# A change to a kernel

A Trainium2 kernel in raw Bass. Each change is traced through the code before it is run; then its result is given, and at the end why.

## The inputs

From the reference program:

~~~python
D_MODEL = 1024
BATCH = 1
SEQ = 512
DEPTH = 4
N_MIXERS = 3
EXPAND = 2
D_INNER = EXPAND * D_MODEL
POOL_WINDOWS = (2, 4, 8, 16)
N_POOL_GROUPS = len(POOL_WINDOWS)
POOL_GROUP = D_INNER // N_POOL_GROUPS
CONV_WIDTH = 3
N_HEADS = 16
QK_NOPE_DIM = 128
QK_ROPE_DIM = 64
V_HEAD_DIM = D_INNER // N_HEADS
Q_LORA_RANK = 384
KV_LORA_RANK = 256
MLA_IN_DIM = Q_LORA_RANK + KV_LORA_RANK + QK_ROPE_DIM + D_INNER
ATTN_SCALE = (QK_NOPE_DIM + QK_ROPE_DIM) ** -0.5
ROPE_BASE = 10000.0
Q_BLOCK = 128
NORM_EPS = 1e-6
MAX_POS_OFFSET = 1024
N_POOL = (DEPTH + 2) // 3
N_CONV = (DEPTH + 1) // 3
N_MLA = DEPTH // 3
DEPTH_2 = 1
HEAD_DIM = 64
SWA_HEADS = 4
SWA_KV_HEADS = 2
SWA_WINDOW = 128
SWA_BLOCK = 128
MOBA_HEADS = 4
MOBA_BLOCK = 256
MOBA_TOPK = 3
MOBA_QCHUNK = 64
DN_HEADS = 4
DN_HEAD_DIM = 128
DN_CONV = 4
DN_CHUNK = 64
D_FF = 2816
FFN_CONV = 3
NEG_INF = -1e30
SWA_Q = SWA_HEADS * HEAD_DIM
SWA_KV = SWA_KV_HEADS * HEAD_DIM
MOBA_W = MOBA_HEADS * HEAD_DIM
def setup_inputs(seed=0):
    out = dict(first_inputs(seed))
    for name, value in second_inputs(seed + 1).items():
        if name != "x":
            out[name + "_2"] = value
    return out
def setup_inputs(seed=0):
    import zlib
    import numpy as np
    out = dict(_drawn_inputs(seed))
    spreads = {}
    factors = {'mla_norm': 8.0,
     'mla_q_norm': 8.0,
     'mla_kv_norm': 8.0,
     'swa_sinks_2': 64.0,
     'ffn_conv_b_2': 3.436}
    for name, (base, spread) in spreads.items():
        noise = np.random.default_rng([zlib.crc32(name.encode()), seed]).standard_normal(out[name].shape)
        drawn = base * np.exp(spread * noise) if base else spread * noise
        out[name] = __import__('jax').numpy.asarray(drawn.astype(out[name].dtype))
    for name, factor in factors.items():
        out[name] = (out[name] * factor).astype(out[name].dtype)
    return out
~~~

## The kernel

This version passes the check below. Parts that the changes do not touch are left out, as marked.

~~~python
import concourse.bass as bass
import concourse.mybir as mybir
from contextlib import ExitStack
F32 = mybir.dt.float32
F32R = mybir.dt.float32r
I32 = mybir.dt.int32
ALU = mybir.AluOpType
ACT = mybir.ActivationFunctionType
AX = mybir.AxisListType
P = 128
S = 512
D = 1024
DI = 2048
DT = D // P
# ... lines 15 to 34 left out
BANKS = 4
# ... lines 36 to 93 left out
        self.made = 0
# ... lines 95 to 104 left out
CHUNKS = S // CHUNK
PAIRS = 2 * CHUNKS
# ... lines 107 to 113 left out
def mixer_steps():
# ... lines 115 to 128 left out
    act += each("nw") + [("avc", 0), ("avc", 1), ("ex", 0), ("oc", 0), ("avc", 2), ("avc", 3), ("ex", 1)]
# ... lines 130 to 133 left out
    def valued(k):
        if k >= 0:
            pe.append(("pv", k))
            act.append(("mc", k))
    for c in range(1, CHUNKS):
        a, b = 2 * c, 2 * c + 1
        pe += [("s", a), ("nv", c), ("s", b)]
        act += [("ex", a)]
# ... lines 142 to 145 left out
        act += [("ex", b)]
# ... lines 147 to 151 left out
    turned(PAIRS - 2)
    pe += [("ns", 2)]
    act += [("nr", 0), ("nr", 1), ("nl", 2)]
    valued(PAIRS - 3)
    act += [("nr", 2)]
    turned(PAIRS - 1)
    pe += [("ns", 3)]
    act += [("nl", 3)]
    valued(PAIRS - 2)
    act += [("nr", 3)]
    valued(PAIRS - 1)
    dve += [("rs", PAIRS - 1), "scaled"] + each("on")
# ... lines 164 to 184 left out
def program(nc, x_in, stream, params_in, consts_in, consts2_in, pos_in, out, phases):
    ctx = ExitStack()
    with ctx:
        def sb(name, shape, dt=F32, on=ctx):
            return on.enter_context(nc.sbuf_tensor(name, shape, dt))
        def sem(name):
            return ctx.enter_context(nc.semaphore(name))
# ... lines 192 to 281 left out
        mixed = sb("mixed", [P, DT, S], F32, over)
        kb, decay = mixed[:, 0:4, :], mixed[:, 4:8, :]
# ... lines 284 to 318 left out
        proj = ctx.enter_context(nc.psum_tensor("proj", [P, BANKS, S], F32))
        aux = ctx.enter_context(nc.psum_tensor("aux", [P, 4, S], F32))
# ... lines 321 to 333 left out
        stat_done = sem("stat_done")
        both_done = sem("both_done")
        std_done = sem("std_done")
        log_done = sem("log_done")
        prod_done = sem("prod_done")
        ah_done = sem("ah_done")
        al_done = sem("al_done")
        silu_done = sem("silu_done")
        gate_done = sem("gate_done")
        tap_done = sem("tap_done")
        x_done = sem("x_done")
        y_scaled, residual_made, residual_copied = sem("y_scaled"), sem("residual_made"), sem("residual_copied")
        pos_loaded = sem("pos_loaded")
        angle_done = sem("angle_done")
        cs_done = sem("cs_done")
        norm_done = sem("norm_done")
        lat_done = sem("lat_done")
        mul_done = sem("mul_done")
        lath_done = sem("lath_done")
        extra_done = sem("extra_done")
        scores_done = sem("scores_done")
        bias_done = sem("bias_done")
        exp_done = sem("exp_done")
        probs_done = sem("probs_done")
        turned = sem("turned")
        pt_done = sem("pt_done")
        pv_done = sem("pv_done")
        og_done = sem("og_done")
        up_done = sem("up_done")
        up_taken = sem("up_taken")
        v_taken = sem("v_taken")
        sums_done = sem("sums_done")
        probs2_done = sem("probs2_done")
        k_rope_in = sem("k_rope_in")
        k_rot_done = sem("k_rot_done")
        k_rope_hi, k_rope_lo = sem("k_rope_hi"), sem("k_rope_lo")
        q_rope_hi, q_rope_lo = sem("q_rope_hi"), sem("q_rope_lo")
        ready = sem("ready")
        dve_step = sem("dve_step")
        consts2_loaded = sem("consts2_loaded")
        conv_done = sem("conv_done")
        heads_in = sem("heads_in")
        pair_scaled = sem("pair_scaled")
        gated = sem("gated")
        x_scaled = sem("x_scaled")
        mix_pe, mix_dve, mix_act = sem("mix_pe"), sem("mix_dve"), sem("mix_act")
        PE_STEP, DVE_STEP, ACT_STEP = (Steps(names) for names in mixer_steps())
        def banks(i):
            return proj[:, i, :] if i < BANKS else aux[:, i - BANKS, :]
        def blocks_of(ap):
            return ap.rearrange("p (b k) -> p b k", k=P)
        def level(l):
            return consts2[:, l * CHUNK:l * CHUNK + CHUNK].unsqueeze(1).broadcast_to([P, 4, CHUNK])
        def head_bank(h, i):
            return (aux if i == 0 else proj)[:, h, :]
        def compact(ap):
            return ap[:, 0:4 * CHUNK].rearrange("p (b k) -> p b k", k=CHUNK)
        def decay_of(h):
            return compact(decay[:, h, :])
        def lower_of(h):
            return compact(kb[:, h, :])
        def within_of(h):
            return compact(kf[:, h, :])
        def pair_of(k):
            tl, qb = k // 4, k % 4
            first = max(qb - 1, 0) if tl < 2 else 0
# ... lines 400 to 405 stand in the diff
            return aux[:, 0, :] if blk % 2 else proj[:, SPARE_BANK, :]
        def update_bank(h):
            return proj[:, 2 + h, :] if h < 2 else aux[:, h - 2, :]
        def pair_heads(tl):
            return (tl, tl + 2) if tl < 2 else (2 * tl - 4, 2 * tl - 3)
        def bias_of(k, head):
            w = pair_of(k)[3]
            return bias_a[:, head, 2 * P - w:] if k < 8 else bias_b[:, head, 4 * P - w:]
        block = ctx.enter_context(nc.Block())
        def par(name, f):
            at = f + PARAMS[name]
            return params[:, bass.ds(at, 1)]
        def con(name, n=1, at=0):
            return consts[:, CONSTS[name] + at:CONSTS[name] + at + n]
        def split_after(n):
            return n + 1 < len(phases)
        def two_norms(n):
            return phases[n + 1] == "mixer"
        def up_bank(j):
            return proj[:, 2 + j % 2, :]
        def up_ready(eng, j, first):
            _, ends, held = UP_TILES[j]
            if ends is not None:
                eng.wait_ge(slot_free, first + ends + RING)
            else:
                eng.wait_ge(up_done, held)
        def up_free(eng, j):
            if j >= 2:
                before = [kind for kind, _, _ in UP_TILES[:j - 1]]
                of_v = before.count("v")
                if before[-1] == "v":
                    eng.wait_ge(v_taken, of_v)
                else:
                    eng.wait_ge(up_taken, len(before) - of_v)
        def score_banks(qb, w):
            return aux[:, 2 * (qb % 2):2 * (qb % 2) + 2, 0:w]
        def stat(kind, qb):
            at = 4 * kind + 2 * (qb % 2)
            return small[:, at:at + 2]
        MAXIMUM, BIAS, SUM, INVERSE = range(4)
        attention_unit = n_units(phases[:phases.index("mla")]) - RING + 2 * 22 if "mla" in phases else 0
        units = n_units(phases)
        assert units % RING in (0, 2)
        @block.sync
        def _(sp):
            sp.dma_start(x[:, 0, :], x_in[:, 0, :]).then_inc(x_loaded[0], 16)
            def load(i, pair):
                sp.wait_ge(stage_free, i * RING + (2 * pair + 2))
                sp.dma_start(w_stage[:, 2 * pair:2 * pair + 2, :], stream[i * 2 + pair, :, :].rearrange("p (u n) -> p u n", u=2)).then_inc(loaded[pair], 16)
            load(0, 0)
            load(0, 1)
            for h in (2, 3):
                sp.dma_start(x[:, 2 * h:2 * h + 2, :], x_in[:, 2 * h:2 * h + 2, :]).then_inc(x_loaded[h + 1], 16)
            with sp.Fori(1, units // RING) as i:
                load(i, 0)
                load(i, 1)
            if units % RING:
                load(units // RING, 0)
            if phases[-1] == "ffn":
                done = x_updates(phases)
                for first, last, copied, summed in STORES:
                    if copied:
                        sp.wait_ge(residual_copied, copied)
                    if summed:
                        sp.wait_ge(x_done, DT * (done - 1) + summed)
                    sp.dma_start(out[:, first:last, :], x[:, first:last, :]).then_inc(stored, 16)
# ... lines 472 to 477 left out
        def _(pool):
# ... lines 479 to 512 left out
            for k in range(PAIRS - 1):
# ... lines 514 to 519 left out
                if k % 4 == 3 or k == PAIRS - 2:
                    blk = min(k // 4, 3)
                    pool.wait_ge(mix_act, ACT_STEP["osq", blk])
                    pool.tensor_tensor(mixed[:, 4:8, blk * P:blk * P + P], mixed[:, 4:8, blk * P:blk * P + P],
# ... lines 524 to 526 left out
        def _(pe):
# ... lines 528 to 530 left out
            def products(bank, blocks, rhs, first_wait=None, hold=False):
                if bank is None:
                    o = aux[:, 0, :]
                else:
                    o = proj[:, bank, :]
                    pe.wait_ge(taken, tile.now(1))
                for b in range(blocks):
# ... lines 538 to 542 left out
                    cols = slice(b % 4 * P, b % 4 * P + P)
# ... lines 544 to 582 left out
            def stats_with_last_square():
                squares.up(DT)
                pe.wait_ge(ssum_done, squares.n - 1)
                pe.matmul(aux[:, 0, :], ones[:, :], ssum[:, :], start=True, stop=False).then_inc(ssum_done, 1)
                pe.wait_ge(sq_done, squares.n)
                pe.matmul(aux[:, 0, :], ones[:, :], sq[:, (squares.n - 1) % 2, :], start=False, stop=True).then_inc(stat_done, 1)
            def residual_sums():
                def residual(j):
                    if j >= 3:
                        pe.wait_ge(residual_copied, j - 2)
                    pe.matmul(aux[:, 1 + j % 3, :], con("ident", P), x[:, RESIDUAL_ON_PE[j], :], start=True, stop=False)
                for j in range(3):
                    residual(j)
                for j, f in enumerate(RESIDUAL_ON_PE):
# ... lines 597 to 599 left out
                    pe.matmul(aux[:, 1 + j % 3, :], con("ident", P), y[:, f, :], start=False, stop=True).then_inc(residual_made, 1)
            def stats():
                if two_sums[0]:
                    pe.wait_ge(both_done, 1)
                    pe.matmul(aux[:, 1, :], ones[:, :], ssum_gain[:, :], start=True, stop=True).then_inc(stat_done, 1)
                    squares.up(DT)
                pe.wait_ge(ssum_done, squares.up(DT))
                pe.matmul(aux[:, 0, :], ones[:, :], ssum[:, :], start=True, stop=True).then_inc(stat_done, 1)
            def latent_attention():
# ... lines 609 to 613 left out
                pe.matmul(aux[:, 0, :], ones[:, :], ssum[:, :], start=True, stop=True).then_inc(stat_done, 1)
                pe.wait_ge(norm_done, 2)
                pe.matmul(aux[:, 1, :], ones[:, :], sum_kv[:, :], start=True, stop=True).then_inc(stat_done, 1)
# ... lines 617 to 620 left out
                pe.matmul(aux[:, 2, :], con("swap", P), q_sin[:, :], start=True, stop=True).then_inc(extra_done, 1)
# ... lines 622 to 625 left out
                def up(stationary_blocks, latent, at=0):
# ... lines 627 to 633 left out
                    for b in range(stationary_blocks):
                        cols, k = slice((at + b) * P, (at + b + 1) * P), latent + b
# ... lines 636 to 651 left out
                def v_up(blk, last):
# ... lines 653 to 655 left out
                    o, toks = up_bank(j), slice(blk * P, blk * P + P)
# ... lines 657 to 667 left out
                def scores(p, qb):
# ... lines 669 to 674 left out
                    q = slice(qb * P, w)
# ... lines 676 to 681 left out
                def turn(p, qb):
                    for h in (1, 0):
                        pe.wait_ge(probs2_done if h else probs_done, 4 * p + qb + 1)
                        for kb in range(qb + 1):
                            keys = slice(kb * P, kb * P + P)
                            mm = pe.transpose(score_banks(qb, S)[:, h, keys], pr[:, qb % 2, h, keys], con("ident", P))
                    mm.then_inc(turned, 1)
                def values(p, qb):
# ... lines 690 to 696 left out
                    for h in range(2):
                        of_head = slice((2 * (p % 2) + h) * P, (2 * (p % 2) + h) * P + P)
                        for kb in range(qb + 1):
                            mm = pe.matmul(proj[:, h, qb * P:qb * P + P], v_heads[:, p // 2 % 2, kb, of_head],
                                           pt[:, qb % 2, h, kb * P:kb * P + P], start=(kb == 0), stop=(kb == qb))
                    mm.then_inc(pv_done, 1)
                def out_blocks(first, n):
                    o, slot = proj[:, tile.n % BANKS, :], unit.n % RING
                    for b in range(first, first + n):
# ... lines 706 to 709 left out
                        cols = slice(b % 4 * P, b % 4 * P + P)
# ... lines 711 to 772 left out
            def made(ins, name):
                ins.then_inc(mix_pe, 1)
                PE_STEP.next(name)
# ... lines 776 to 802 left out
            def delta_products():
# ... lines 804 to 807 left out
                for h in HEADS:
                    pe.wait_ge(heads_in, 12 + 2 * (h + 1))
                    pe.wait_ge(mix_act, ACT_STEP["sk", h])
# ... lines 811 to 813 left out
                pe.wait_ge(mix_act, ACT_STEP["sq", 3])
# ... lines 815 to 833 left out
                tiles(1)
                for h in HEADS:
                    pe.wait_ge(mix_act, ACT_STEP["edt", h])
                    made(per_block(h, 0, None, lambda blk: vf[:, h, blk * P:blk * P + P], turn=True), ("vt", h))
                tiles(1)
                for h in HEADS:
                    pe.wait_ge(mix_act, ACT_STEP["vb", h])
                    made(per_block(h, 0, None, lambda blk: kf[:, h, blk * P:blk * P + P], turn=True), ("kt", h))
                tiles(1)
                for h in HEADS:
                    pe.wait_ge(mix_act, ACT_STEP["kd", h])
                    made(per_chunk(h, 0, tokens_of(kf, h), tokens_of(kb, h)), ("g1", h))
                tiles(1)
                for h in HEADS:
                    pe.wait_ge(mix_dve, DVE_STEP["lt", h])
                    made(per_chunk(h, 0, tokens_of(kf, h), tokens_of(qf, h)), ("g2", h))
                tiles(1)
            def inverse():
                for h in HEADS:
                    pe.wait_ge(mix_dve, DVE_STEP["at", h])
                    made(per_chunk(h, 0, chunk_of(xt, h), ident_of), ("x1", h))
                pe.wait_ge(taken, tile.now() + BANKS)
                for h in HEADS:
                    made(spread_row(h, 1, 32 + h), ("bg2", h))
                for l in range(1, LEVELS):
                    for h in HEADS:
                        if l == 1:
                            pe.wait_ge(mix_act, ACT_STEP["xc", h])
                            pe.wait_ge(mix_dve, DVE_STEP["qd", h])
                        else:
                            pe.wait_ge(mix_dve, DVE_STEP[f"xt{l - 1}", h])
                        made(per_chunk(h, 1, chunk_of(e_mat, h), chunk_of(x_mat, h)), (f"y{l}", h))
                    for h in HEADS:
                        pe.wait_ge(mix_act, ACT_STEP[f"yc{l}", h])
                        mm = per_chunk(h, 0, chunk_of(y_mat, h), chunk_of(xt, h))
                        if l < LEVELS - 1:
                            mm = per_chunk(h, 1, chunk_of(xt, h), chunk_of(y_mat, h))
                        made(mm, (f"p{l}", h))
                attend(0)
                for half in range(2):
                    for first in (0, 2):
                        pair = ((first, CHUNK * half), (first + 1, CHUNK - CHUNK * half))
                        for h, r in pair:
                            if half:
                                pe.wait_ge(mix_pe, PE_STEP["wh", first + 1])
                            else:
                                pe.wait_ge(mix_dve, DVE_STEP[f"xt{LEVELS - 1}", h])
                        for blk in range(4):
                            for h, r in pair:
                                mm = pe.matmul(head_bank(h, 0)[:, blk * P + r:blk * P + r + CHUNK],
                                               blocks_of(vf[:, h, :])[r:r + CHUNK, blk, :], xt[r:r + CHUNK, h, blk, :],
                                               start=True, stop=True)
                                if blk == 3:
                                    made(mm, ("wt" if half else "wh", h))
                for h in HEADS:
                    if h >= 2:
                        pe.wait_ge(mix_act, ACT_STEP["nw", h - 2])
                    for blk in range(4):
                        for r in (0, CHUNK):
                            mm = pe.matmul(update_bank(h)[r:r + CHUNK, blk * P:blk * P + P], xt[r:r + CHUNK, h, blk, :],
                                           vbeta[r:r + CHUNK, h, blk, :], start=True, stop=True)
                    made(mm, ("u", h))
            def attend(k):
                _, qb, first, w = pair_of(k)
                tl = k // 4
                if k == 1:
# ... lines 900 to 905 stand in the diff
                    mm = pe.matmul(pair_scores(k)[:, t, :], q[:, qb * P:qb * P + P], keys[:, first:first + w],
                                   start=True, stop=True)
                made(mm, ("s", k))
            def new_values(c):
                r = CHUNK * (c % 2)
                toks = slice(c * CHUNK, c * CHUNK + CHUNK)
                pe.wait_ge(mix_dve, DVE_STEP["st", c - 1])
                for h in HEADS:
                    mm = pe.matmul(aux[r:r + CHUNK, 0, h * P:h * P + P], vf[:, h, toks], state[:, h, :],
                                   start=(h == 0), stop=True, skip_group_check=True)
                made(mm, ("nv", c))
            def output_and_update(c, last_value):
                blk, r = c // 2, CHUNK * (c % 2)
                toks = slice(c * CHUNK, c * CHUNK + CHUNK)
                if c:
                    pe.wait_ge(mix_act, ACT_STEP["oc", c - 1] if last_value < 0 else
                               max(ACT_STEP["oc", c - 1], ACT_STEP["mc", last_value]))
                    for h in HEADS:
                        pe.matmul(aux[:, 1, h * CHUNK:h * CHUNK + CHUNK], state[:, h, :], qf[:, h, toks],
                                  start=(h == 0), stop=False, skip_group_check=True)
                    pe.wait_ge(mix_dve, DVE_STEP["vn", c])
                else:
                    pe.wait_ge(mix_dve, DVE_STEP["uc", 3])
                def values_of(h):
                    return vnew[r:r + CHUNK, h * P:h * P + P] if c else vbeta[0:CHUNK, h, 0, :]
                for h in HEADS:
                    mm = pe.matmul(aux[:, 1, h * CHUNK:h * CHUNK + CHUNK], values_of(h), within_of(h)[r:r + CHUNK, blk, :],
                                   start=(c == 0 and h == 0), stop=True, skip_group_check=True)
                made(mm, ("o", c))
                if c < CHUNKS - 1:
                    for h in HEADS:
                        mm = pe.matmul(aux[:, 0, h * P:h * P + P], kdec[r:r + CHUNK, h, blk, :], values_of(h),
                                       start=(h == 0), stop=True, skip_group_check=True)
                    made(mm, ("su", c))
            def turn_values_in(blk):
                if blk < 2:
                    pe.wait_ge(mix_act, ACT_STEP["nw", 2 + blk])
                else:
                    pe.wait_ge(mix_act, ACT_STEP["avc", blk - 2])
                for i, v in enumerate((a_kv[:, 1, :], b_v[:, 0, :], b_v[:, 1, :])):
                    mm = pe.transpose(aux[:, 2 + blk % 2, i * P:i * P + P], v[:, blk * P:blk * P + P], con("ident", P))
                made(mm, ("av", blk))
            def turn(k):
                w = pair_of(k)[3]
                pe.wait_ge(mix_act, ACT_STEP["pc", k - 1] if k else ACT_STEP["avc", 3])
                if k < PAIRS - 1:
                    pe.wait_ge(pair_scaled, k + 1)
                else:
                    pe.wait_ge(mix_dve, DVE_STEP["scaled"])
                for t in range(2):
                    for kb_ in range(w // P):
                        mm = pe.transpose(aux[:, 2 + t, kb_ * P:kb_ * P + P],
                                          probs[:, k % 3, t, kb_ * P:kb_ * P + P], con("ident", P))
                made(mm, ("t", k))
            def values(k, outputs_read):
                if k < 0:
# ... lines 962 to 973 stand in the diff
                made(mm, ("pv", k))
            def output_sums(blk):
                pe.wait_ge(mix_act, ACT_STEP["osq", blk] if blk < 2 else max(ACT_STEP["osq", blk], ACT_STEP["nl", blk - 2]))
                made(pe.matmul(norm_bank(blk), ones[:, :], squares_of(blk), start=True, stop=True), ("ns", blk))
            def hybrid_mixer():
                project_in(14)
                delta_products()
                inverse()
                attend(1)
                turn_values_in(0)
                turn_values_in(1)
                output_and_update(0, -1)
                turn_values_in(2)
                turn_values_in(3)
                for c in range(1, CHUNKS):
                    a, b = 2 * c, 2 * c + 1
                    attend(a)
                    new_values(c)
                    attend(b)
                    turn(a - 2)
                    output_and_update(c, a - 4)
# ... lines 995 to 1001 stand in the diff
                pe.wait_ge(mix_act, ACT_STEP["ex", PAIRS - 1])
                assert (tile.n + TOGETHER) % BANKS == SPARE_BANK
                pe.wait_ge(taken, tile.now(TOGETHER))
                out_products(0)
                turn(PAIRS - 2)
                output_sums(2)
                out_products(1)
                values(PAIRS - 3, CHUNKS - 1)
                turn(PAIRS - 1)
                output_sums(3)
                values(PAIRS - 2, CHUNKS - 1)
                out_products(2)
                values(PAIRS - 1, CHUNKS - 1)
                for k in range(EARLY_OUT, DT):
                    out_products(k)
                tile.up(TOGETHER)
                pe.wait_ge(mix_act, ACT_STEP["nl", 2])
                for t in range(DT - TOGETHER):
                    products(tile.n % BANKS, DT, of_mixed)
                al.up(DT)
            def out_products(k):
                pe.wait_ge(al_done, al.n + k + 1)
                hi, lo = of_mixed(k)
                for t in range(TOGETHER):
                    b = k * TOGETHER + t
                    if b % 4 == 0:
                        pe.wait_ge(stage_free, unit.now(1 + RING))
                    o, slot, cols = proj[:, (tile.n + t) % BANKS, :], unit.n % RING, slice(b % 4 * P, b % 4 * P + P)
                    pe.matmul(o, w_hi[:, slot, cols], hi, start=(k == 0), stop=False)
                    pe.matmul(o, w_hi[:, slot, cols], lo, start=False, stop=False)
                    mm = pe.matmul(o, w_lo[:, slot, cols], hi, start=False, stop=(k == DT - 1))
                    if b % 4 == 3:
                        mm.then_inc(slot_free, 1)
                        unit.up()
            def together(tiles_of, first_wait, ks):
                pe.wait_ge(taken, tile.now(TOGETHER))
                for k in range(ks):
                    first_wait(k)
                    hi, lo = tiles_of(k)
                    for t in range(TOGETHER):
                        b = k * TOGETHER + t
                        if b % 4 == 0:
                            pe.wait_ge(stage_free, unit.now(1 + RING))
                        o, slot, cols = proj[:, (tile.n + t) % BANKS, :], unit.n % RING, slice(b % 4 * P, b % 4 * P + P)
                        pe.matmul(o, w_hi[:, slot, cols], hi, start=(k == 0), stop=False)
                        pe.matmul(o, w_hi[:, slot, cols], lo, start=False, stop=False)
                        mm = pe.matmul(o, w_lo[:, slot, cols], hi, start=False, stop=(k == ks - 1))
                        if b % 4 == 3:
                            mm.then_inc(slot_free, 1)
                            unit.up()
                tile.up(TOGETHER)
            pe.wait_ge(stage_free, RING)
            if phases[0] == "final":
                stats()
            for n, ph in enumerate(phases):
                if ph.startswith("pool"):
                    project_in(IT)
                    with Rolled(pe, 4, {unit: 12, tile: 8}) as g:
                        for t in range(4):
                            products(tile.n % BANKS, 8, of_x)
                        for t in range(4):
                            products(tile.n % BANKS, 4, lambda c: (act_h[:, g * 4 + (4 + c), :], act_l[:, g * 4 + (4 + c), :]),
                                     (lambda c: pe.wait_ge(al_done, al.n + IT)) if t == 0 else None)
                    project_out(IT, 4, al.n + IT)
                    al.up(2 * IT)
# ... lines 1067 to 1088 left out
        def _(act):
# ... lines 1090 to 1092 left out
            def his(n):
                for _ in range(n):
# ... lines 1095 to 1101 left out
                    act.activation(w_hi[:, u % RING, :], w_stage[:, u % RING, :], ACT.Copy).then_inc(hi_done, 1)
# ... lines 1103 to 1118 left out
            def deviation(ahead, twice=False):
                if ahead:
                    his(4)
                if twice:
                    stds.up()
                    act.wait_ge(stat_done, stds.n)
                    act.activation(std[:, :], aux[:, 1, :], ACT.Ln, bias=con("eps2"), scale=1.0 / D).then_inc(log_done, 1)
# ... lines 1126 to 1128 left out
                    act.activation(r_final[:, :], aux[:, 0, :], ACT.Ln, bias=con("eps"), scale=1.0 / D).then_inc(log_done, 1)
# ... lines 1130 to 1136 left out
                act.activation(std[:, :], aux[:, 0, :], ACT.Ln, bias=con("eps"), scale=1.0 / D).then_inc(log_done, 1)
# ... lines 1138 to 1147 left out
            def grouped_out_tiles_of_y():
                for t in range(DT):
# ... lines 1150 to 1152 left out
                    square(proj[:, tile.n % BANKS, :])
# ... lines 1154 to 1156 left out
            def out_tiles_of_y(per_tile):
                act.preload_act_table_set(LOG_AND_EXP)
                with Rolled(act, DT // 4, {unit: 4 * per_tile, tile: 4, sqs: 4}):
                    for t in range(4):
                        his(per_tile - 1)
                        act.wait_ge(slot_free, unit.now(1))
                        square(proj[:, tile.n % BANKS, :])
# ... lines 1164 to 1174 left out
            def operand(slot, wait, value):
                act.wait_ge(wait, value)
                act.activation(act_h[:, slot, :], prod[:, :], ACT.Copy).then_inc(ah_done, 1)
            def latent_attention():
# ... lines 1179 to 1185 left out
                for bank, n, to in ((0, 384, std), (1, 256, std_kv)):
                    stds.up()
                    act.wait_ge(stat_done, stds.n)
                    act.activation(to[:, :], aux[:, bank, :], ACT.Sqrt, bias=con("eps"), scale=1.0 / n).then_inc(std_done, 1)
# ... lines 1190 to 1197 left out
                for t in range(IT):
# ... lines 1199 to 1207 left out
                    if t == 14:
                        act.wait_ge(k_rot_done, 1)
                        act.activation(k_rope_h[:, :], k_rot[:, :], ACT.Copy).then_inc(k_rope_hi, 1)
                assert unit.n == attention_unit + 4
                v_tiles = iter([j for j, (kind, _, _) in enumerate(UP_TILES) if kind == "v"])
                def take_v(quad, blk):
                    j = next(v_tiles)
                    up_ready(act, j, attention_unit)
                    act.activation(v_heads[:, quad % 2, blk, :], up_bank(j), ACT.Copy).then_inc(v_taken, 1)
# ... lines 1217 to 1225 left out
                def copy_turned(p, qb):
# ... lines 1227 to 1230 left out
                    act.activation(pt[:, qb % 2, :, 0:w], score_banks(qb, w), ACT.Copy).then_inc(pt_done, 1)
                def rope_hi(p):
                    act.wait_ge(up_taken, 6 * p + 5)
                    for h in range(2):
                        half = slice(64 * h, 64 * h + 64)
                        act.activation(q_rope[half, h, :], qr[half, p % 2, :], ACT.Copy).then_inc(q_rope_hi, 1)
                def heads_hi(p):
                    for h in range(2):
                        act.wait_ge(og_done, 2 * p + h + 1)
                        act.activation(act_h[:, 2 * p + h, :], og[:, h, :], ACT.Copy).then_inc(ah_done, 1)
# ... lines 1241 to 1274 left out
            def hybrid_mixer():
                act.dma_start(consts2[:, :], consts2_in).then_inc(consts2_loaded, 16)
                ins, convs = Count(), Count()
                def made(i, name):
                    i.then_inc(mix_act, 1)
                    act.wait_ge(mix_act, ACT_STEP.next(name))
                made(act.activation(nega[32:36, :], params[32:36, PARAMS["a_log"]:PARAMS["a_log"] + 1], ACT.Exp), "nega")
                made(act.activation(nega[32:36, :], nega[32:36, :], ACT.Copy, scale=-1.0), "minus")
# ... lines 1283 to 1290 left out
                def front_tile(i):
# ... lines 1292 to 1295 left out
                    elif kind == "v":
                        conv_tile(vf[:, h, :])
                    elif kind == "k":
                        conv_tile(kf[:, h, :], squares8[:, h, :])
                    elif kind == "q":
# ... lines 1301 to 1339 left out
                his_of(1)
                for h in HEADS:
                    act.wait_ge(mix_pe, PE_STEP["vt", h])
                    for blk in range(4):
                        ins = act.activation(vbeta[:, h, blk, :], head_bank(h, 0)[:, blk * P:blk * P + P], ACT.Copy,
                                             scale=cols[:, blk, h:h + 1])
                    made(ins, ("vb", h))
                his_of(1)
                for h in HEADS:
                    act.wait_ge(mix_dve, DVE_STEP["kbe", h])
                    for blk in range(4):
                        ins = act.activation(kdec[:, h, blk, :], head_bank(h, 0)[:, blk * P:blk * P + P], ACT.Copy,
                                             scale=ckd[:, blk, h:h + 1])
                    made(ins, ("kd", h))
                his_of(3)
                for h in HEADS:
                    act.wait_ge(mix_pe, PE_STEP["x1", h])
                    made(act.activation(x_mat[:, h, :, :], compact(head_bank(h, 0)), ACT.Copy), ("xc", h))
                for h in HEADS:
                    act.wait_ge(mix_pe, PE_STEP["bg2", h])
                    made(act.activation(egl[:, h, :], head_bank(h, 1)[:, CHUNK - 1::CHUNK], ACT.Exp), ("egl", h))
                    made(act.activation(eg[:, h, :, :], blocks_of(head_bank(h, 1)), ACT.Exp), ("eg", h))
                for l in range(1, LEVELS):
                    for h in HEADS:
                        act.wait_ge(mix_pe, PE_STEP[f"y{l}", h])
                        made(act.activation(y_mat[:, h, :, :], compact(head_bank(h, 1)), ACT.Copy), (f"yc{l}", h))
                    if l == 1:
                        act.wait_ge(consts2_loaded, 16)
                        act.wait_ge(mix_dve, DVE_STEP["e1", 3])
                    for i in range(2 * l - 2, 2 * l) if l <= BIASES // 2 else ():
                        if i < 4:
                            to, dist, slope = bias_a[:, i, :], consts2[:, CONSTS2["dist_swa"]:CONSTS2["dist_swa"] + 2 * P], SLOPES_SWA[i]
                        else:
                            to, dist, slope = bias_b[:, i - 4, :], consts2[:, CONSTS2["dist"]:CONSTS2["dist"] + 4 * P], SLOPES_MOBA[i - 4]
                        made(act.activation(to, dist, ACT.Copy, scale=-slope), ("fill", i))
                for h in HEADS:
                    act.wait_ge(mix_pe, PE_STEP["wt", h])
                    made(act.activation(vf[:, h, :], head_bank(h, 0), ACT.Copy, scale=-1.0), ("nw", h))
                def values_in(blk):
                    act.wait_ge(mix_pe, PE_STEP["av", blk])
                    made(act.activation(v_tok[:, blk, :, :], blocks_of(aux[:, 2 + blk % 2, 0:3 * P]), ACT.Copy), ("avc", blk))
                def exponentials(k):
                    tl, w = k // 4, pair_of(k)[3]
                    act.wait_ge(mix_dve, DVE_STEP["mx", k])
                    if k >= 2:
                        act.wait_ge(pair_scaled, k - 1)
                    for t in range(2):
                        e = act.activation(probs[:, k % 3, t, 0:w], pair_scores(k)[:, t, :], ACT.Exp, scale=-1.0,
                                           bias=soft[:, k % 2, 0, t:t + 1], accum_out=soft[:, k % 2, 1, t:t + 1])
                    if tl < 2:
                        for t in range(2):
                            sink = PARAMS["sinks"] + 2 * tl + t
                            e = act.activation(soft[:, k % 2, 2, t:t + 1], params[:, sink:sink + 1], ACT.Exp,
                                               bias=soft[:, k % 2, 0, t:t + 1])
                    made(e, ("ex", k))
                def turned(k):
                    w = pair_of(k)[3]
                    act.wait_ge(mix_pe, PE_STEP["t", k])
                    made(act.activation(probs_t[:, k % 2, :, 0:w], aux[:, 2:4, 0:w], ACT.Copy), ("pc", k))
                def outputs_in(c):
                    act.wait_ge(mix_pe, PE_STEP["o", c])
                    made(act.activation(mixed[:, 4:8, c * CHUNK:c * CHUNK + CHUNK],
                                        aux[:, 1, 0:4 * CHUNK].rearrange("p (h k) -> p h k", k=CHUNK), ACT.Copy), ("oc", c))
                def valued(k):
                    if k < 0:
# ... lines 1405 to 1411 stand in the diff
                    act.activation(act_h[:, k, :], mixed[:, k, :], ACT.Copy).then_inc(ah_done, 1)
                values_in(0)
                values_in(1)
                exponentials(0)
                outputs_in(0)
                values_in(2)
                values_in(3)
                exponentials(1)
                for c in range(1, CHUNKS):
                    a, b = 2 * c, 2 * c + 1
                    exponentials(a)
                    turned(a - 2)
                    outputs_in(c)
                    if c % 2:
                        toks = slice(c // 2 * P, c // 2 * P + P)
                        made(act.activation(squares_of(c // 2), mixed[:, 4:8, toks], ACT.Square), ("osq", c // 2))
                    valued(a - 3)
                    exponentials(b)
                    turned(b - 2)
                    valued(b - 3)
                def norm_log(blk):
                    act.wait_ge(mix_pe, PE_STEP["ns", blk])
                    made(act.activation(squares_of(blk), blocks_of(norm_bank(blk)), ACT.Ln, bias=con("eps"), scale=1.0 / P), ("nl", blk))
                def norm_root(blk):
                    made(act.activation(squares_of(blk), squares_of(blk), ACT.Exp, scale=-0.5), ("nr", blk))
                norm_log(0)
                norm_log(1)
                turned(PAIRS - 2)
                norm_root(0)
                norm_root(1)
                norm_log(2)
                valued(PAIRS - 3)
                norm_root(2)
                turned(PAIRS - 1)
                norm_log(3)
                valued(PAIRS - 2)
                norm_root(3)
                valued(PAIRS - 1)
                act.wait_ge(mix_dve, DVE_STEP["on", 3])
                for k in range(4, DT):
                    hi_of_mixed(k)
                hi_of_mixed(3)
            act.dma_start(params[:, 0:DT], params_in[:, 0:DT]).then_inc(norm_loaded, 16)
            act.dma_start(x[:, 1, :], x_in[:, 1, :]).then_inc(x_loaded[1], 16)
            act.dma_start(x[:, 2:4, :], x_in[:, 2:4, :]).then_inc(x_loaded[2], 16)
            act.wait_ge(stage_free, RING)
            act.preload_act_table_set(LOG_AND_EXP)
            act.wait_ge(norm_loaded, 16)
            for f in range(DT):
                act.wait_ge(x_loaded[f if f < 2 else f // 2 + 1], 16)
                operand_hi(f, NORM_OF[phases[0]])
                if f < 4:
                    his(1)
                if f == 4:
                    act.dma_start(params[:, DT:], params_in[:, DT:]).then_inc(consts_loaded, 16)
                    act.dma_start(consts[:, :], consts_in).then_inc(consts_loaded, 16)
            for f in range(DT):
                square(x[:, f, :])
                if f % 2:
                    his(1)
            act.wait_ge(consts_loaded, 32)
            deviation(False)
            for n, ph in enumerate(phases):
                nxt = NORM_OF[phases[n + 1]] if split_after(n) else None
                ahead = split_after(n) and phases[n + 1] in GROUPED
                twice = split_after(n) and two_norms(n)
# ... lines 1478 to 1515 left out
                if ph == "ffn":
# ... lines 1517 to 1535 left out
                    for j, f in enumerate(RESIDUAL_ON_PE):
                        act.wait_ge(residual_made, j + 1)
                        act.activation(x[:, f, :], aux[:, 1 + j % 3, :], ACT.Copy).then_inc(residual_copied, 1)
        @block.vector
        def _(dve):
# ... lines 1541 to 1545 left out
            def bank(n_units):
                unit.up(n_units)
                dve.wait_ge(slot_free, unit.now() + RING)
                return proj[:, tile.n % BANKS, :]
# ... lines 1550 to 1655 left out
            def latent_attention():
# ... lines 1657 to 1682 left out
                for t in range(IT):
# ... lines 1684 to 1691 left out
                    if t == 13:
                        dve.wait_ge(extra_done, 1)
                        dve.tensor_tensor(k_rot[:, :], k_rot[:, :], aux[:, 2, :], ALU.add).then_inc(k_rot_done, 1)
# ... lines 1695 to 1716 left out
                def rope_lo(p):
                    dve.wait_ge(q_rope_hi, 2 * p + 2)
                    for h in range(2):
                        mine, other = slice(64 * h, 64 * h + 64), slice(64 - 64 * h, 128 - 64 * h)
# ... lines 1721 to 1740 left out
                def gated_heads(p):
                    dve.wait_ge(pv_done, 4 * p + 4)
                    for h in range(2):
                        dve.tensor_tensor(og[:, h, :], proj[:, h, :], zs[:, 2 * p + h, :], ALU.mult).then_inc(og_done, 1)
# ... lines 1745 to 1790 left out
            def hybrid_mixer():
# ... lines 1792 to 1807 left out
                def made(ins, name):
                    ins.then_inc(mix_dve, 1)
                    dve.wait_ge(mix_dve, DVE_STEP.next(name))
# ... lines 1811 to 1813 left out
                for name in FRONT:
# ... lines 1815 to 1821 left out
                    elif name[0] == "z":
# ... lines 1823 to 1838 left out
                def normed(to, h, lengths, name, step):
                    dve.wait_ge(mix_act, ACT_STEP[step, h])
# ... lines 1841 to 1849 left out
                dve.wait_ge(mix_act, ACT_STEP["tanh"])
# ... lines 1851 to 1853 left out
                dve.wait_ge(mix_act, ACT_STEP["ln"])
# ... lines 1855 to 1868 left out
                dve.wait_ge(mix_act, ACT_STEP["cexp"])
# ... lines 1870 to 1908 left out
                for h in HEADS:
                    dve.wait_ge(mix_act, ACT_STEP["eg", h])
# ... lines 1911 to 1924 left out
                def scale_of(k):
                    sums = soft[:, k % 2, 1, :]
                    dve.wait_ge(mix_act, ACT_STEP["ex", k])
# ... lines 1928 to 1930 left out
                def maxima(k):
                    tl, w = k // 4, pair_of(k)[3]
                    dve.wait_ge(mix_pe, PE_STEP["s", k])
                    for t, head in enumerate(pair_heads(tl)):
                        scores = pair_scores(k)[:, t, :]
                        ins = dve.tensor_tensor_reduce(scores, scores, bias_of(k, head), -1.0,
                                                       less_sinks[:, 2 * tl + t:2 * tl + t + 1] if tl < 2 else 3e38,
                                                       ALU.add, ALU.min, soft[:, k % 2, 0, t:t + 1])
                    made(ins, ("mx", k))
                def lo_of_mixed(k):
                    als.up()
                    dve.wait_ge(ah_done, als.now())
                    dve.tensor_tensor(act_l[:, k, :], mixed[:, k, :], act_h[:, k, :].bitcast(F32),
                                      ALU.subtract).then_inc(al_done, 1)
                dve.wait_ge(mix_act, ACT_STEP["fill", BIASES - 1])
                def update_state(c):
                    dve.wait_ge(mix_pe, PE_STEP["su", c])
                    for h in HEADS:
                        if c:
                            ins = dve.scalar_tensor_tensor(state[:, h, :], state[:, h, :], egl[:, h, c:c + 1],
                                                           aux[:, 0, h * P:h * P + P], ALU.mult, ALU.add)
                        else:
                            ins = dve.tensor_copy(state[:, h, :], aux[:, 0, h * P:h * P + P])
# ... lines 1954 to 1961 left out
                for c in range(1, CHUNKS):
# ... lines 1963 to 1966 left out
                    made(dve.tensor_tensor(blocks_of(vnew[r:r + CHUNK, :]), blocks_of(aux[r:r + CHUNK, 0, :]),
# ... lines 1968 to 1975 left out
                scale_of(PAIRS - 1)
                for t in range(2):
                    ins = dve.tensor_scalar(probs[:, (PAIRS - 1) % 3, t, :], probs[:, (PAIRS - 1) % 3, t, :],
                                            soft[:, (PAIRS - 1) % 2, 1, t:t + 1], None, ALU.mult)
                made(ins, "scaled")
                lo_of_mixed(2)
                for blk in range(4):
                    toks = slice(blk * P, blk * P + P)
                    dve.wait_ge(mix_act, ACT_STEP["nr", blk])
                    dve.wait_ge(gated, blk + 1)
                    made(dve.scalar_tensor_tensor(mixed[:, 4:8, toks], mixed[:, 4:8, toks], par("dn_norm", 0), squares_of(blk),
# ... lines 1987 to 2086 left out
def weight_blocks(a, phase):
# ... lines 2088 to 2142 left out
    if phase == "mixer":
# ... lines 2144 to 2148 left out
        for name in FRONT:
            if name == "ba":
                tile(ba, 0)
            elif name[0] == "z":
# ... lines 2153 to 2243 left out
~~~

## The check

Each version is built for the chip and then run in the instruction-level simulator with its race detector on. The run must end, and the outputs must be finite and agree with the reference within bounds. A version can fail by a data race, a semaphore race, a deadlock, NaN or inf, wrong values, a read of memory that it has not written, or a refusal by the build. The simulator fills memory that was never written with NaN and refuses most reads of bytes that still belong to an earlier tile.

## Change 1, to the kernel above

~~~diff
--- before.py
+++ after.py
@@ -400,6 +400,10 @@
             return tl, qb, first * P, (qb + 1 - first) * P
         def pair_scores(k):
             return proj[:, 2 * (k % 2):2 * (k % 2) + 2, 0:pair_of(k)[3]]
+        def among_scores(k):
+            return k % 2 == 1 and k <= PAIRS - 5
+        def values_bank(k):
+            return proj[:, 0, 0:P] if among_scores(k) else aux[:, 1, 2 * P:3 * P]
         def squares_of(blk):
             return osq[:, blk, :, :] if blk < 2 else blocks_of(cy[:, blk - 2, :])
         def norm_bank(blk):
@@ -900,6 +904,8 @@
                     pe.wait_ge(mix_dve, DVE_STEP["uc", 1])
                 if k >= 2:
                     pe.wait_ge(mix_act, ACT_STEP["ex", k - 2])
+                if k % 2 == 0 and k >= 6:
+                    pe.wait_ge(mix_act, ACT_STEP["mc", k - 5])
                 for t in range(2):
                     part = slice(64 * t, 64 * t + 64)
                     q, keys = (a_q[part, tl, :], a_kv[part, 0, :]) if tl < 2 else (b_q[part, tl - 2, :], b_k[part, tl - 2, :])
@@ -962,12 +968,14 @@
                     return
                 tl, qb, first, w = pair_of(k)
                 pe.wait_ge(mix_act, max(ACT_STEP["pc", k], ACT_STEP["oc", outputs_read]))
-                if k:
-                    pe.wait_ge(mix_act, ACT_STEP["mc", k - 1])
+                if among_scores(k):
+                    pe.wait_ge(mix_act, ACT_STEP["ex", k + 3])
+                elif k:
+                    pe.wait_ge(mix_act, ACT_STEP["mc", k - 2 if among_scores(k - 1) else k - 1])
                 for kb_ in range(w // P):
                     for t, head in enumerate(pair_heads(tl)):
                         at = 64 * t if tl < 2 else P + 64 * head
-                        mm = pe.matmul(aux[64 * t:64 * t + 64, 1, 2 * P:3 * P],
+                        mm = pe.matmul(values_bank(k)[64 * t:64 * t + 64, :],
                                        v_tok[:, first // P + kb_, at // P, at % P:at % P + 64],
                                        probs_t[:, k % 2, t, kb_ * P:kb_ * P + P],
                                        start=(kb_ == 0), stop=(kb_ == w // P - 1), skip_group_check=True)
@@ -995,7 +1003,7 @@
                     values(a - 3, c)
                     turn(b - 2)
                     values(b - 3, c)
-                pe.wait_ge(mix_act, ACT_STEP["ex", PAIRS - 2])
+                pe.wait_ge(mix_act, max(ACT_STEP["ex", PAIRS - 2], ACT_STEP["mc", PAIRS - 5]))
                 pe.wait_ge(mix_dve, DVE_STEP["vn", CHUNKS - 1])
                 output_sums(0)
                 output_sums(1)
@@ -1405,7 +1413,7 @@
                         return
                     tl, qb = k // 4, k % 4
                     act.wait_ge(mix_pe, PE_STEP["pv", k])
-                    made(act.activation(mixed[:, tl, qb * P:qb * P + P], aux[:, 1, 2 * P:3 * P], ACT.Copy), ("mc", k))
+                    made(act.activation(mixed[:, tl, qb * P:qb * P + P], values_bank(k), ACT.Copy), ("mc", k))
                     if qb == 3 and tl < 3:
                         hi_of_mixed(tl)
                 def hi_of_mixed(k):
~~~

### Trace

1. The diff, in order.
   - New helpers: `among_scores(k)` is true for odd k up to `PAIRS - 5`. `values_bank(k)` is `proj[:, 0, 0:P]` for those k, else the old `aux[:, 1, 2 * P:3 * P]`.
   - `attend(k)`: a new wait on `ACT_STEP["mc", k - 5]` for even k >= 6.
   - `values(k)`: the wait on `mc` of k-1 becomes `ex` of k+3 for odd early pairs. It becomes `mc` of k-2 when k-1 is such a pair, else stays k-1. The destination is `values_bank(k)`.
   - After the loop: the wait becomes the max of `ex` of PAIRS-2 and `mc` of PAIRS-5.
   - ScalarE `valued(k)`: reads `values_bank(k)`.

2. Constants. The mixer's `range(4)` blocks of 128 with two chunks each (`blk, r = c // 2, CHUNK * (c % 2)`) give CHUNK 64, CHUNKS 8, PAIRS 16. `among_scores` therefore holds for k = 1, 3, 5, 7, 9, 11. `pair_scores(k)` is proj banks 0 and 1 for even k, 2 and 3 for odd k. The moved values share bank 0 with the t=0 scores of even pairs.

3. PE order in trip c: `attend(2c)`, `new_values(c)`, `attend(2c+1)`, `turn(2c-2)`, `output_and_update(c, 2c-4)`, `values(2c-3, c)`, `turn(2c-1)`, `values(2c-2, c)`. The odd value of trip c is k = 2c-3, so k+3 = 2c, the even pair just scored. Trip 1 has `values(-1)`, which returns, and `values(0)`, which is in aux.

4. Can `values(k)` overwrite live scores in bank 0? In trip 2, `attend(4)` fills banks 0 and 1. DVE's `maxima(4)` rewrites them in place and then signals `mx`. `exponentials(4)` waits for `mx` 4, reads both t, then signals `ex` 4. `values(1)` waits for `ex` 4. Trip 5: k = 7 waits for `ex` 10, and trip 7: k = 11 waits for `ex` 14. Both readers are finished before the write. `made(e, ("ex", k))` sits on the last activation for tl < 2, the sink one. ScalarE is strict FIFO and the name stands after both reads, so that update also covers them.

5. Can the next scores overwrite values not yet copied? The next writer of bank 0 after `values(2c-3)` is `attend(2c+2)`, whose new wait is `mc` of 2c-3. For k' = 6 this is `mc` 1, for 10 it is `mc` 5, for 14 it is `mc` 9. For k' = 4 no odd value has been computed, so the bound at 6 is right. `attend` of odd k writes banks 2 and 3 only, and `maxima(b)` and `exponentials(b)` read only those. No other engine holds bank 0 while `values` writes or ScalarE copies, so the Trainium skill's PSUM page collision rule (bank × quadrant) is respected.

6. The last of them: `values(11)` in trip 7 has no later `attend` to guard it. The following writers of proj are `output_sums(0)` in `SPARE_BANK` and `out_products(0)`. Both come after the wait on `max(ex 14, mc 11)`, which covers the copy of pair 11. The closing line is `ACT_STEP["mc", PAIRS - 5]`. Whatever number `SPARE_BANK` has, bank 0 is free by then.

7. The aux side with the wait removed. Even k = 2c-2 now waits for `mc` of k-2 = 2c-4, the previous user of aux bank 1 columns 256 to 383. Values: k=2 waits `mc` 0, k=12 waits `mc` 10. k=13 is outside `among_scores` and 12 is even, so it waits `mc` 12; k=14 waits 13; k=15 waits 14. k=0 has no earlier value pair before it. ScalarE's copy of k-1 now reads proj, a different bank. Does any other reader of aux bank 1 overlap? `outputs_in(c)` does read it, yet the kept `ACT_STEP["oc", outputs_read]` wait with outputs_read = c covers it.

8. `output_and_update(c)` writes aux bank 1 and its start clears bits over the whole bank. It waits for `mc` of 2c-4, the latest even value, the only kind there by then. No accumulation is open in it: matmuls complete in program order, and `values` closes its own sum before the next call. The odd `values` uses start at kb_ == 0 per 64-partition half. That clears quadrants 0-1 for t=0 and 2-3 for t=1 of bank 0, leaving the halves independent. The scores later written there all use `start=True`, so no stale bits are added.

9. Row tiles: `attend` uses 64-row operands and sends t=0 to bank 0 or 2, t=1 to the next bank. `values` uses all 128 rows. The two kinds meet in bank 0 only across the waits of steps 4 and 5, so no concurrent row-tile writes to a bank.

10. Deadlock question. ScalarE in trip c does `ex` 2c, `pc` 2c-2, `oc` c, optional `osq`, `mc` 2c-3, `ex` 2c+1, `pc` 2c-1, `mc` 2c-2. The new wait for `ex` 2c precedes `oc` c, which `values(2c-3, c)` already needs, so it adds no edge. The new wait in `attend(2c)` is for `mc` 2c-5 from trip c-1. Its ScalarE predecessors there are `ex` 2c-2, `pc` 2c-4 and `oc` c-1, whose PE producers are all issued in trip c-1. It also comes after `values(2c-5)`. In trip 3 that is `mc` 1, whose `pv` 1 was issued in trip 2. After the loop, `mc` 11 needs `pv` 11, issued in trip 7, and ScalarE reaches it before `ex` 15. No cycle. The DVE and pool loop interiors are partly left out, but no edge toward them is new.

11. Did the removed `mc` k-1 wait protect `probs_t`? Its slot k%2 is rewritten by `turned(k+2)` after PE step `t` k+2. `turn(k+2)` is issued after `values(k)`: `turn(2c-1)` follows `values(2c-3)`, and `turn(2c)` in the next trip follows `values(2c-2)`. PE completion in order makes that sound. Reads of `probs_t` still wait for `pc` k.

12. Operands and names. `values_bank(k)[64 * t:64 * t + 64, :]` is 64 partitions by 128 fp32 starting at 0 or 64, as before. ScalarE copies [128,128] PSUM to SBUF, the same shape. `ex` indices reach 14 and `mc` indices 12, all listed in the step sequence; the counts of increments are unchanged, so `mix_act` thresholds keep their meaning. `hi_of_mixed` at k = 3, 7, 11 follows `made`, which waits on the copy itself.

13. Weighing: no fault was found. The riskiest new access is `values(k)` writing bank 0 between two even score pairs. It is closed before by `ACT_STEP["ex", k + 3]` and after by `ACT_STEP["mc", k - 5]`, with the post-loop max for pair 11. The forecast is that this version passes.

Verdict before the run: it passes the check (chance of passing: 93 in 100).

### Result

The version passed the check. It also gave the right result on a Trainium2 chip.

## Why change 1 passed

A near version failed with a data race:

~~~text
PsumBankConflict: PSUM bank conflict (core 0): Activation READ(aux) and the earlier PE WRITE(aux) both use PSUM bank 5, partitions 0-31, and nothing orders them: the earlier instruction is PE instruction #7860 and engine Activation is only synchronized with PE instructions through #7853.
Prior Instruction I-6143 :  PE Matmult out=[dt.float32@aux_set+768:[[2048, 64], [1, 128]]] in=[dt.float32@probs_t_set+128:[[2048, 128], [1, 128]], dt.float32@v_tok_set+768:[[1536, 128], [1, 64]]] start_tensor_calc=False stop_tensor_calc=True tile_size=(128, 64) tile_position=(0, 0) 
[cut]
~~~

From that version to this one:

~~~diff
--- before.py
+++ after.py
@@ -401,6 +401,8 @@
         def pair_scores(k):
             return proj[:, 2 * (k % 2):2 * (k % 2) + 2, 0:pair_of(k)[3]]
-        def values_at(k):
-            return slice((2 + k % 2) * P, (3 + k % 2) * P)
+        def among_scores(k):
+            return k % 2 == 1 and k <= PAIRS - 5
+        def values_bank(k):
+            return proj[:, 0, 0:P] if among_scores(k) else aux[:, 1, 2 * P:3 * P]
         def squares_of(blk):
             return osq[:, blk, :, :] if blk < 2 else blocks_of(cy[:, blk - 2, :])
@@ -903,4 +905,6 @@
                 if k >= 2:
                     pe.wait_ge(mix_act, ACT_STEP["ex", k - 2])
+                if k % 2 == 0 and k >= 6:
+                    pe.wait_ge(mix_act, ACT_STEP["mc", k - 5])
                 for t in range(2):
                     part = slice(64 * t, 64 * t + 64)
@@ -965,10 +969,12 @@
                 tl, qb, first, w = pair_of(k)
                 pe.wait_ge(mix_act, max(ACT_STEP["pc", k], ACT_STEP["oc", outputs_read]))
-                if k > 1:
-                    pe.wait_ge(mix_act, ACT_STEP["mc", k - 2])
+                if among_scores(k):
+                    pe.wait_ge(mix_act, ACT_STEP["ex", k + 3])
+                elif k:
+                    pe.wait_ge(mix_act, ACT_STEP["mc", k - 2 if among_scores(k - 1) else k - 1])
                 for kb_ in range(w // P):
                     for t, head in enumerate(pair_heads(tl)):
                         at = 64 * t if tl < 2 else P + 64 * head
-                        mm = pe.matmul(aux[64 * t:64 * t + 64, 1, values_at(k)],
+                        mm = pe.matmul(values_bank(k)[64 * t:64 * t + 64, :],
                                        v_tok[:, first // P + kb_, at // P, at % P:at % P + 64],
                                        probs_t[:, k % 2, t, kb_ * P:kb_ * P + P],
@@ -998,5 +1004,5 @@
                     turn(b - 2)
                     values(b - 3, c)
-                pe.wait_ge(mix_act, ACT_STEP["ex", PAIRS - 2])
+                pe.wait_ge(mix_act, max(ACT_STEP["ex", PAIRS - 2], ACT_STEP["mc", PAIRS - 5]))
                 pe.wait_ge(mix_dve, DVE_STEP["vn", CHUNKS - 1])
                 output_sums(0)
@@ -1408,5 +1414,5 @@
                     tl, qb = k // 4, k % 4
                     act.wait_ge(mix_pe, PE_STEP["pv", k])
-                    made(act.activation(mixed[:, tl, qb * P:qb * P + P], aux[:, 1, values_at(k)], ACT.Copy), ("mc", k))
+                    made(act.activation(mixed[:, tl, qb * P:qb * P + P], values_bank(k), ACT.Copy), ("mc", k))
                     if qb == 3 and tl < 3:
                         hi_of_mixed(tl)
~~~

In the near version `values_at(k)` gave even and odd pairs different columns of one bank, `aux[:, 1, ...]`, and of the earlier `mc` copies `values(k)` waited only for `ACT_STEP["mc", k - 2]`. The Matmult in the message writes `aux_set+768`, column 256 of that bank, so k is even. Its `v_tok_set+768` and `probs_t_set+128` fit k = 2 or 6. The Activation read is likely the copy of pair k - 1 from columns 384 to 511; the message does not name it.

The deciding rule is on the PSUM page and in the message: conflicts go by bank and 32-partition quadrant, so disjoint columns do not help.

Here `values_bank(k)` puts odd pairs 1 to 11 in proj bank 0, so the copy of k - 1 and the products of k are in different banks. Pairs 13 to 15 stay in aux and wait for `mc` of k - 1.

The easiest place to break is bank 0, shared with even scores. `ACT_STEP["ex", k + 3]` holds the values until those scores are read. `ACT_STEP["mc", k - 5]` holds the next even scores until the values are copied. `ACT_STEP["mc", PAIRS - 5]` covers pair 11 before `output_sums(0)`. Versions without these waits: not run.

The trace in hindsight. The forecast was right. Steps 4 to 7 decided it: both sides of the bank 0 sharing, the last pair 11, and in step 7 "reads proj, a different bank", which is what the near version lacked. Step 12 is false in "mc indices 12": the rewritten wait also names `mc` 13 for pair 14 and `mc` 14 for pair 15, as step 7 itself says. Step 12's "all listed in the step sequence" rested partly on left-out lines of `mixer_steps`, and step 10 on left-out DVE and pool lines. The run ended without deadlock or race, which settles both for the simulator; the chip's right result is a separate finding.

To carry over. When a wait on the previous copy out of PSUM is loosened to double-buffer, check that the two buffers lie in different banks or quadrants, not merely different columns. If the new bank has another tenant, check the wait in both directions and after the last loop trip.
